# A change to a kernel

A Trainium2 kernel in Tile. Each change is traced through the code before it is run; then its result is given, and at the end why.

## The inputs

From the reference program:

~~~python
D_MODEL = 2048
BATCH = 1
SEQ = 256
DEPTH = 2
N_MIXERS = 2
N_CONV_LAYERS = (DEPTH + 1) // 2
N_DN_LAYERS = DEPTH // 2
CONV_KERNEL = 31
DN_HEAD_K = 128
DN_HEAD_V = 128
DN_NUM_K_HEADS = D_MODEL // DN_HEAD_K
DN_NUM_V_HEADS = 2 * DN_NUM_K_HEADS
DN_KEY_DIM = DN_NUM_K_HEADS * DN_HEAD_K
DN_VALUE_DIM = DN_NUM_V_HEADS * DN_HEAD_V
DN_QKV_DIM = 2 * DN_KEY_DIM + DN_VALUE_DIM
DN_IN_DIM = DN_QKV_DIM + DN_VALUE_DIM + 4 * DN_NUM_V_HEADS
DN_SHORT_CONV = 5
CHUNK = 64
FFN_HIDDEN = ((8 * D_MODEL // 3 + 255) // 256) * 256
RMS_EPS = 1e-6
LN_EPS = 1e-5
kernel_name = "hybrid_conformer_gdn_encoder"
~~~

The reference program's inputs, by name, type and shape:

~~~text
x: float32 [1, 256, 2048]
mix_norm: float32 [2, 2048]
ffn_norm: float32 [2, 2048]
final_norm: float32 [2048]
cv_w_pw1: float32 [1, 2048, 4096]
cv_b_pw1: float32 [1, 4096]
cv_w_dw: float32 [1, 31, 2048]
cv_b_dw: float32 [1, 2048]
cv_ln_g: float32 [1, 2048]
cv_ln_b: float32 [1, 2048]
cv_w_pw2: float32 [1, 2048, 2048]
cv_b_pw2: float32 [1, 2048]
dn_w_in: float32 [1, 2048, 12416]
dn_w_conv: float32 [1, 5, 8192]
dn_a_log: float32 [1, 2, 32]
dn_dt_bias: float32 [1, 2, 32]
dn_norm_w: float32 [1, 128]
dn_w_out: float32 [1, 4096, 2048]
ffn_w_gate_up: float32 [2, 2048, 11264]
ffn_w_down: float32 [2, 5632, 2048]
~~~

## The kernel

This version passes the check below. Parts that the changes do not touch are left out, as marked.

~~~python
from contextlib import ExitStack, nullcontext
import concourse.bass as bass
import concourse.tile as tile
from concourse import mybir
from concourse._compat import with_exitstack
F32 = mybir.dt.float32
F32R = mybir.dt.float32r
AF = mybir.ActivationFunctionType
ALU = mybir.AluOpType
AX = mybir.AxisListType
P = 128
S = 256
D = 2048
KD = D // P
FFN = 5632
KF = FFN // P
NKH = 16
NVH = 32
TAPS = 31
CK = 8
CS = 4
NEG = -1.0e30
PSB = {"lin": 3, "sum": 1, "a": 1, "b": 2, "g": 1}
HP = 550
OUT0 = 26
LAST = 2500
ORDER = "q0 zzz q1 zzzzzzzz q2 v0 q3 zzz v1 q4 v2 q5 zzz v3 q6 v4 q7 zzz v5 v6 zzzz v7 zzzzzzzz".split()
LAG = 6
STEP = 3
CHAIN = 1200
FIRST = 4
SHIFTED = 6
NPE = [5] * 12 + [6, 6, 6, 13]
NPOOL = [11] * 12 + [11, 11, 11, 4]
NDIAG = 16
WP = 800
RAW = 3
HI = 4
XB = 6
FIRSTS = 4
PRE = 4
MORE = 2
PAR = {}
_n = 0
for _name, _w in (
    ("mixn", 2 * KD), ("ffnn", 2 * KD), ("finn", KD), ("bpw1", 2 * KD),
    ("bdw", KD), ("lng", KD), ("lnb", KD), ("bpw2", KD), ("wcv", 64 * 5), ("nw", 1),
    ("alog", 1), ("dtb", 1), ("wdw", KD * TAPS),
):
    PAR[_name] = _n
    _n += _w
NPAR = _n
CST = {}
NRES = PAR["wdw"]
_n = 0
for _name, _w in (
    ("ident", P), ("ones", P), ("le", P), ("ge", P), ("lt", P), ("gt", P), ("maskf", P), ("maskb", P),
    ("sel", 16), ("bmask", 4), ("fm", 1), ("bm", 1), ("sgn", 1), ("mhalf", 1),
    ("eps6", 1), ("eps5", 1),
# ... lines 60 to 62 left out
NCST = _n
def fv(ap, off, *dims):
    return bass.AP(ap.tensor, ap.offset + off, [list(ap.ap[0]), *[list(d) for d in dims]])
class Trunk:
    def __init__(self, ctx, tc, x, par, cst, pw1, pw2, win, wout, gu, dn, out):
# ... lines 68 to 70 left out
        nc = self.nc
        pool = lambda name, **kw: ctx.enter_context(tc.tile_pool(name=name, bufs=1, **kw))
        self.cp = pool("const")
        self.wp = pool("weights")
        self.sp = pool("small")
        self.xp = pool("acts")
        self.ps = pool("psum", space=bass.MemoryType.PSUM)
        self.uid = 0
        self.pending = None
        self.tasks = None
        self.ahead = self.more = None
        self.split_ahead = []
        self.turn = False
        self.parts, self.nsplit = None, 0
        self.cst = self.cp.tile([P, NCST], F32, name="cst_sb")
        self.par = self.cp.tile([P, NRES], F32, name="par_sb")
        self.dram = pool("scratch", space=bass.MemoryType.DRAM)
        self.h_d = self.dram.tile([P, KD, S], F32, name="h_d")
    def new_h(self):
        self.hs = ExitStack()
        hp = self.hs.enter_context(self.tc.tile_pool(name=self.nm("resid"), bufs=1))
        self.h = [hp.tile([P, S], F32, tag=f"h{k}", name=self.nm(f"h{k}")) for k in range(KD)]
    def load_h(self, src, a=0, b=KD):
        for k in range(a, b):
            self.nc.sync.dma_start(self.h[k], src[:, k, :])
    def load_first(self, srcs):
        nc = self.nc
        raws = [self.raw_tile() for _ in range(2 * len(srcs))]
        part = lambda c, a, b: [
            nc.sync.dma_start(raws[c // CK * len(srcs) + i][:, (a + c % CK) * P : (b + c % CK) * P],
                              s[:, (c + a) * P : (c + b) * P]) for i, s in enumerate(srcs)]
        self.load_h(self.x, 0, 1)
        nc.scalar.dma_start(self.par, self.par_d[:, :NRES])
        part(0, 0, CS)
        self.load_h(self.x, 1, CS)
        part(CS, 0, CS)
        self.load_h(self.x, CS, CK)
        part(CK, 0, CK)
        self.load_h(self.x, CK, KD)
        nc.sync.dma_start(self.cst, self.cst_d)
        self.ahead = [raws[: len(srcs)], raws[len(srcs) :]]
    def free_h(self):
        self.hs.close()
    def nm(self, base):
        self.uid += 1
        return f"{base}_{self.uid}"
    def c(self, name, i=0, n=None):
        w = n if n is not None else 1
        return self.cst[:, CST[name] + i : CST[name] + i + w]
    def mat(self, name):
        return self.cst[:, CST[name] : CST[name] + P]
    def p(self, name, i=0):
        return self.par[:, PAR[name] + i : PAR[name] + i + 1]
    def raw_tile(self):
        self.turn = not self.turn
        pool = self.more if self.more is not None and self.turn else self.wp
        return pool.tile([P, CK * P], F32, tag="raw", bufs=RAW, name=self.nm("raw"))
    def raw_weights(self, src, k0, n):
        raw = self.raw_tile()
        self.raw_dma = self.nc.sync.dma_start(raw[:, : n * P], src[:, k0 * P : (k0 + n) * P])
        return raw
    def halves(self, raw, i, n, pool=None):
        nc = self.nc
        r = raw[:, i * P : (i + n) * P]
        self.nsplit += 1
        bufs = XB if pool else HI
        if self.parts is not None and self.nsplit % 3 == 0:
            pool, bufs = self.parts, MORE
        hi, lo = ((pool or self.wp).tile([P, CS * P], F32R, tag=t, bufs=bufs, name=self.nm(t))[:, : n * P] for t in ("hi", "lo"))
        with self.tc.high_priority(WP):
            nc.scalar.copy(hi, r)
            nc.vector.tensor_tensor(lo, r, hi.bitcast(F32), op=ALU.subtract)
        return [(hi[:, x * P : (x + 1) * P], lo[:, x * P : (x + 1) * P]) for x in range(n)]
    def products(self, srcs, kt, acts, wide=False, tags=("lin",), pool=None, order=None):
        nc = self.nc
        order = order or range(kt)
        accs = [self.ps.tile([P, 512], F32, tag=t, bufs=PSB[t], name=self.nm("acc")) for t in tags]
        for k0 in range(0, kt, CK):
            n = min(CK, kt - k0)
            raws = self.ahead.pop(0) if self.ahead else [self.raw_weights(s, k0, n) for s in srcs]
            for i in range(0, n, CS):
                m = min(CS, n - i)
                ws = [self.split_ahead.pop(0) if self.split_ahead else self.halves(r, i, m, pool) for r in raws]
                for x in range(k0 + i, k0 + i + m):
                    k = order[x]
                    a = acts[k]
                    first, last = x == 0, x == kt - 1
                    for acc, w in zip(accs, ws):
                        hi, lo = w[k - k0 - i]
                        if wide:
                            if not first:
                                nc.tensor.matmul(acc[:, S:], lo, a[:, :S], start=False, stop=False)
                            nc.tensor.matmul(acc, hi, a, start=first, stop=last)
                            if first:
                                nc.tensor.matmul(acc[:, S:], lo, a[:, :S], start=False, stop=False)
                        else:
                            nc.tensor.matmul(acc[:, :S], hi, a[:, :S], start=first, stop=False)
                            nc.tensor.matmul(acc[:, :S], hi, a[:, S:], start=False, stop=False)
                            nc.tensor.matmul(acc[:, :S], lo, a[:, :S], start=False, stop=last)
                if self.tasks is not None:
                    self.step()
        if self.pending is not None:
            with self.tc.high_priority(HP):
                self.rstd = self.pending()
            self.pending = None
        return [(acc[:, :S], acc[:, S:]) if wide else acc[:, :S] for acc in accs]
    def spawn(self, task):
        self.tasks.append([self.now, task])
    def step(self):
        self.now += 1
        for t in list(self.tasks):
            if t[0] <= self.now:
                with self.tc.high_priority(CHAIN):
                    n = next(t[1], None)
                if n is None:
                    self.tasks.remove(t)
                else:
                    t[0] = self.now + n
    def linear(self, src, kt, acts, wide=False):
        return self.products([src], kt, acts, wide)[0]
    def split(self, dst, src, eng=None):
        nc = self.nc
        nc.scalar.copy(dst[:, :S], src)
        (eng or nc.vector).tensor_tensor(dst[:, S:], src, dst[:, :S].bitcast(F32), op=ALU.subtract)
    def norm_begin(self):
        self.ss = self.sp.tile([P, S], F32, tag="ss", bufs=2, name=self.nm("ss"))
        self.ss_n = 0
        self.xs = [None] * KD
    def norm_tile(self, k, wname, wi, prep=True, first=None):
# ... lines 200 to 202 left out
        if prep:
            xs = self.xp.tile([P, 2 * S], F32R, tag=f"xs{k}", name=self.nm(f"xs{k}"))
# ... lines 205 to 212 left out
        if self.ss_n:
            sq = (first or self.sp).tile([P, S], F32, tag="m" if first else "sq", bufs=4 if first else 1, name=self.nm("sq"))
        last = not prep and k == KD - 1
# ... lines 216 to 218 left out
        else:
            (nc.vector if last else nc.gpsimd).tensor_tensor(sq, h, h, op=ALU.mult)
        self.rest = sq if last else None
        if last:
            self.warm(AF.Sqrt, self.ss)
        elif self.ss_n:
            (nc.vector if first else nc.gpsimd).tensor_tensor(self.ss, self.ss, sq, op=ALU.add)
        self.ss_n += 1
    def token_sum(self, *ts):
        acc = self.ps.tile([P, S], F32, tag="sum", bufs=PSB["sum"], name=self.nm("tsum"))
        for n, t in enumerate(ts):
            self.nc.tensor.matmul(acc, self.mat("ones"), t, start=(n == 0), stop=(n == len(ts) - 1))
        return acc
    def warm(self, func, after):
        t = self.sp.tile([P, 1], F32, tag="warm", bufs=1, name=self.nm("warm"))
        self.nc.scalar.activation(t, after[:, :1], func)
    def rsqrt(self, src, scale, eps, then=None, out=None):
        nc = self.nc
        r = self.sp.tile([P, S], F32, tag="rstd", bufs=2, name=self.nm("rstd"))
        nc.scalar.activation(r, src, AF.Sqrt, scale=scale, bias=eps)
        if then is not None:
            self.warm(then, r)
        out = r if out is None else out
        nc.vector.reciprocal(out, r)
        return out
    def norm_end(self):
        ss = [self.ss] if self.rest is None else [self.ss, self.rest]
        self.pending = lambda: self.rsqrt(self.token_sum(*ss), 1.0 / D, self.c("eps6"))
    def conv_module(self, next_norm):
        nc, tc, sp = self.nc, self.tc, self.sp
        self.new_h()
        self.load_first([self.pw1[0], self.pw1[KD]])
        with tc.tile_pool(name="conv", bufs=1, reuse_waits="tile") as cv:
            self.norm_begin()
            with tc.high_priority(HP):
                for k in range(KD):
                    self.norm_tile(k, "mixn", 0, first=cv)
            self.norm_end()
            xs = self.xs
            new = lambda tag, bufs: cv.tile([P, S], F32, tag=tag, bufs=bufs, name=self.nm(tag))
            half = TAPS // 2
            wdw = cv.tile([P, KD * TAPS], F32, name="wdw")
            nc.sync.dma_start(wdw, self.par_d[:, NRES:])
            ups = []
            for i in range(4):
                up = cv.tile([P, S + 2 * half], F32, name=f"up{i}")
                nc.gpsimd.memset(up[:, :half], 0.0)
                nc.gpsimd.memset(up[:, half + S :], 0.0)
                ups.append(up)
            us, ds = [], []
            shift = None
            sums = {}
            def add(key, t, n, last):
                if n == 0:
                    tag = "a" if key == "s1" else "sum"
                    sums[key] = self.ps.tile([P, S], F32, tag=tag, bufs=PSB[tag], name=self.nm(key))
                nc.tensor.matmul(sums[key], self.mat("ones"), t, start=(n == 0), stop=last)
            def second(j):
                d = us[j]
                if j < SHIFTED:
                    nc.gpsimd.tensor_tensor(d, d, shift, op=ALU.subtract)
                if j >= FIRST:
                    add("s1", d, j - FIRST, j == KD - 1)
                sq = new("lsq", 2)
                self.sq_done = nc.scalar.activation(sq, d, AF.Square)
                add("s2", sq, j, j == KD - 1)
                ds.append(d)
            for j in range(KD):
                if j == 0:
# ... lines 288 to 290 left out
                rstd = self.rstd
                ta, tg = new("ta", 2), new("tg", 2)
                up = ups[j % 4]
                u = up[:, half : half + S]
# ... lines 295 to 297 left out
                with tc.high_priority(LAST if j == KD - 1 else 0):
                    nc.vector.tensor_tensor(tg, pg, rstd, op=ALU.mult)
                    nc.scalar.activation(tg, tg, AF.Sigmoid, bias=self.p("bpw1", KD + j))
                    nc.vector.scalar_tensor_tensor(u, ta, self.p("bpw1", j), tg, op0=ALU.add, op1=ALU.mult)
                    w = lambda t: wdw[:, j * TAPS + t : j * TAPS + t + 1]
                    x = lambda t: up[:, t : t + S]
                    acc = new(f"a{j}", 1)
                    npe, npool = NPE[j], NPOOL[j]
                    own = None
                    if j == KD - 1:
                        own = self.ps.tile([P, S], F32, tag="b", bufs=PSB["b"], name=self.nm("own"))
                    diags = []
                    for t in range(2, 2 + npe):
                        g = cv.tile([P, P], F32, tag="diag", bufs=NDIAG, name=self.nm("diag"))
                        nc.scalar.activation(g, self.mat("ident"), AF.Copy, scale=w(t))
                        diags.append(g)
                    r = [self.ps.tile([P, S], F32, tag=g, bufs=PSB[g], name=self.nm("r")) for g in ("b", "g")]
                    for n, g in enumerate(diags):
                        nc.tensor.matmul(r[0], g, x(2 + n), start=(n == 0), stop=(n == npe - 1))
                    if j < SHIFTED:
                        nc.scalar.activation(r[1], x(1), AF.Copy, scale=w(1))
                    else:
                        nc.vector.scalar_tensor_tensor(r[1], x(1), w(1), shift, op0=ALU.mult, op1=ALU.subtract)
                    nc.scalar.activation(acc, x(0), AF.Identity, scale=w(0), bias=self.p("bdw", j))
                    for t in range(2 + npe, 2 + npe + npool):
                        m = new("m", 4)
                        scaled = nc.scalar.activation(m, x(t), AF.Copy, scale=w(t))
                        nc.gpsimd.tensor_tensor(acc, acc, m, op=ALU.add)
                    rs = (own, r[1]) if own else r
                    for n, t in enumerate(range(2 + npe + npool, TAPS)):
                        o = rs[n % 2]
                        if n == 0 and own:
                            nc.vector.tensor_scalar(o, x(t), w(t), None, op0=ALU.mult)
                        else:
                            nc.vector.scalar_tensor_tensor(o, x(t), w(t), o, op0=ALU.mult, op1=ALU.add)
                    if own:
                        self.more = cv
                        with tc.issue_after(self.raw_dma.ins):
                            raws = [self.raw_weights(self.pw2[c], 0, CK) for c in range(FIRSTS)]
                        pre = [None] * FIRSTS
                        def highs(c):
                            r = raws[c][:, : CS * P]
                            hi, lo = (cv.tile([P, CS * P], F32R, tag=t, bufs=XB, name=self.nm(t)) for t in ("hi", "lo"))
                            nc.scalar.copy(hi, r)
                            pre[c] = (r, hi, lo)
                        def weights(c, after):
                            r, hi, lo = pre[c]
                            with tc.issue_after(after.ins):
                                nc.vector.tensor_tensor(lo, r, hi.bitcast(F32), op=ALU.subtract)
                            pre[c] = [(hi[:, x * P : (x + 1) * P], lo[:, x * P : (x + 1) * P]) for x in range(CS)]
                        with tc.issue_after(scaled.ins):
                            for c in range(PRE):
                                highs(c)
                    if own:
                        part = new("part", 1)
                        nc.vector.tensor_copy(part, own)
                        for o in (r[1], r[0]):
                            t = nc.vector.tensor_tensor(part, o, part, op=ALU.add)
                        weights(0, t)
                        t = nc.vector.tensor_tensor(acc, acc, part, op=ALU.add)
                        weights(1, t)
                        weights(2, t)
                    else:
                        for o in r:
                            nc.vector.tensor_tensor(acc, acc, o, op=ALU.add)
                us.append(acc)
                if j < FIRST:
                    add("s1", acc, j, j == FIRST - 1)
                if j == KD - 1:
                    self.warm(AF.Sqrt, tg)
                if j == FIRST - 1:
                    shift = new("shift", 1)
                    nc.scalar.activation(shift, sums["s1"], AF.Copy, scale=1.0 / (FIRST * P))
                    for i in range(FIRST):
                        second(i)
                elif j >= FIRST:
                    second(j)
            dm, dq, var = new("dm", 1), new("dq", 1), new("var", 1)
            lr, ml = (self.ps.tile([P, S], F32, tag="b", bufs=PSB["b"], name=self.nm("ln")) for _ in range(2))
            order = range(KD)
            ys = [cv.tile([P, 2 * S], F32R, tag=f"y{j}", name=self.nm("y")) for j in order]
            with tc.high_priority(HP), tc.manual_schedule(engines={mybir.EngineType.DVE, mybir.EngineType.Activation}):
                nc.vector.tensor_scalar(dm, sums["s1"], 1.0 / D, None, op0=ALU.mult)
                nc.scalar.activation(dq, sums["s1"], AF.Square, scale=1.0 / D)
                known = nc.vector.scalar_tensor_tensor(var, sums["s2"], 1.0 / D, dq, op0=ALU.mult, op1=ALU.subtract)
                rt = self.sp.tile([P, S], F32, tag="rstd", bufs=2, name=self.nm("rstd"))
                nc.scalar.activation(rt, var, AF.Sqrt, scale=1.0, bias=self.c("eps5"))
                self.warm(AF.Silu, rt)
                nc.vector.reciprocal(lr, rt)
                nc.vector.tensor_tensor(ml, dm, lr, op=ALU.mult)
                for n in range(KD + 4):
                    if n < KD:
                        nc.vector.tensor_tensor(ds[n], ds[n], lr, op=ALU.mult)
                    if 0 <= n - 1 < KD:
                        d = ds[n - 1]
                        ml_done = nc.vector.tensor_tensor(d, d, ml, op=ALU.subtract)
                        ml_done = ml_done if n < 5 else ml_kept
                        ml_kept = ml_done
                        nc.scalar.activation(d, d, AF.Silu, scale=self.p("lng", n - 1), bias=self.p("lnb", n - 1))
                    if 0 <= n - 2 < KD:
                        nc.scalar.copy(ys[n - 2][:, :S], ds[n - 2])
                    if 0 <= n - 4 < KD:
                        y = ys[n - 4]
                        nc.vector.tensor_tensor(y[:, S:], ds[n - 4], y[:, :S].bitcast(F32), op=ALU.subtract)
            self.norm_begin()
            weights(3, known)
            with tc.issue_after(ml_done.ins):
                self.ahead, self.split_ahead = [raws], pre[:PRE]
                first = self.products(self.pw2[:FIRSTS], KD, ys, wide=True, tags=("lin", "lin", "lin", "g", "a")[:FIRSTS], pool=cv, order=order)
            self.more = None
            self.turn = False
            for j in range(KD):
                a0, a1 = first[j] if j < FIRSTS else self.linear(self.pw2[j], KD, ys, wide=True)
                nc.vector.scalar_tensor_tensor(
                    self.h[j], a0, self.p("bpw2", j), self.h[j], op0=ALU.add, op1=ALU.add)
                nc.vector.tensor_tensor(self.h[j], a1, self.h[j], op=ALU.add)
                self.norm_tile(j, *next_norm)
            self.norm_end()
    def ffn(self, layer, next_norm, prep=True, store=False):
        nc, tc, sp = self.nc, self.tc, self.sp
        xs = self.xs
        with tc.tile_pool(name=f"ffn{layer}", bufs=1, reuse_waits="tile") as fp:
            hid = []
            for j in range(KF):
                self.more = fp if j > 1 else None
                new = lambda tag: fp.tile([P, S], F32, tag=tag, bufs=2, name=self.nm(tag))
                g0, g1 = self.linear(self.gu[layer, j], KD, xs, wide=True)
                rstd = self.rstd
                tg, tu, hf = new("tg"), new("tu"), new("hf")
                nc.scalar.copy(tg, g1)
                nc.vector.tensor_tensor(tg, g0, tg, op=ALU.add)
                nc.vector.tensor_tensor(tg, tg, rstd, op=ALU.mult)
                nc.scalar.activation(tg, tg, AF.Silu)
                nc.gpsimd.tensor_tensor(tg, tg, rstd, op=ALU.mult)
                u0, u1 = self.linear(self.gu[layer, KF + j], KD, xs, wide=True)
                nc.scalar.copy(tu, u1)
                nc.vector.tensor_tensor(tu, u0, tu, op=ALU.add)
                nc.vector.tensor_tensor(hf, tu, tg, op=ALU.mult)
                hs = fp.tile([P, 2 * S], F32R, tag=f"hs{j}", name=self.nm("hs"))
                self.split(hs, hf)
                hid.append(hs)
            self.norm_begin()
            for j in range(KD):
                for acc in self.linear(self.dn[layer, j], KF, hid, wide=True):
                    nc.vector.tensor_tensor(self.h[j], acc, self.h[j], op=ALU.add)
                if store:
                    nc.sync.dma_start(self.h_d[:, j, :], self.h[j])
                self.norm_tile(j, *next_norm, prep=prep)
            self.more = None
            self.norm_end()
    def deltanet(self, next_norm):
# ... lines 449 to 451 left out
        self.c_d = dram.tile([NVH, 2 * S], F32, name="c_d")
        self.a_d = [dram.tile([P, 1024], F32, name=f"a_d{v}") for v in range(NVH)]
        self.z_d = [dram.tile([P, S], F32, name=f"z_d{v}") for v in range(NVH)]
        self.y_d = [dram.tile([P, S], F32, name=f"y_d{v}") for v in range(NVH)]
        G = NKH // 2
        with (tc.tile_pool(name="dn0", bufs=1, reuse_waits="tile") as d0,
              tc.tile_pool(name="dn1", bufs=1, reuse_waits="tile") as d1):
# ... lines 459 to 462 left out
            self.v, self.gated, self.inv, self.rt, self.heads_done = {}, 0, {}, {}, [False] * G
            xd = {}
            for what in ORDER:
                n = int(what[1:]) if what[0] in "qv" else 0
                if what[0] == "q":
                    self.dn_qk(n, xd)
                elif what[0] == "v":
                    for i in range(4 * n, 4 * n + 4):
# ... lines 471 to 481 left out
        with (tc.tile_pool(name="out0", bufs=1, reuse_waits="tile") as o0,
              tc.tile_pool(name="out1", bufs=1, reuse_waits="tile") as o1):
            ys = []
            for v in range(NVH):
                y = o0.tile([P, S], F32, tag="y", bufs=4, name=self.nm("y"))
                nc.sync.dma_start(y, self.y_d[v])
                t = (o0 if v < OUT0 else o1).tile([P, 2 * S], F32R, tag=f"ys{v}", name=self.nm("ys"))
                self.split(t, y)
                ys.append(t)
            self.norm_begin()
            first = self.products(self.wout[:3], NVH, ys, wide=True, tags=("lin", "lin", "lin"))
            for j in range(KD):
                for acc in first[j] if j < 3 else self.linear(self.wout[j], NVH, ys, wide=True):
                    nc.vector.tensor_tensor(self.h[j], acc, self.h[j], op=ALU.add)
                self.norm_tile(j, *next_norm)
            self.norm_end()
    DN = {
        "t": (S, 2), "u": (S, 2), "th": (S, 2), "s2": (S, 3), "qk": (S, 4), "sq": (S, 2), "kk": (4 * P, 1), "kq": (4 * P, 1),
        "cb": (2 * S, 2), "e": (768, 2), "am": (1024, 2), "ar": (1024, 2), "zr": (S, 4), "xd": (16 * P, 2),
        "w0": (1024, 1), "pd": (1024, 1), "F": (256, 1), "pb": (16 * P, 2), "z32": (8 * P, 1), "z64": (8 * P, 1), "bl": (8 * 64, 1),
        "w1s": (S, 2), "w2s": (S, 2), "rx": (S, 2), "ot": (S, 4), "on": (S, 2), "v": (S, 6),
        "stk": (1024, 1), "tri": (1024, 1), "na": (1, 1), "nwh": (1, 1), "dg": (128, 1), "cr": (64, 1),
        "os": (8, 2), "rt": (24, 4), "rs": (S, 1),
    }
    EARLY = {"stk", "tri", "z32", "z64", "bl", "xd", "w0", "pd", "F", "cb", "e", "am", "kk", "kq", "qk", "rs", "sq"}
    def d(self, tag, rows=P):
        n, bufs = self.DN[tag]
        pool = self.d0 if tag in self.EARLY else self.d1
        return pool.tile([rows, n], F32, tag=tag, bufs=bufs, name=self.nm(tag))
    def pst(self, tag, rows=P):
        n, bufs = S if tag in ("b", "sum") else 4 * P, PSB[tag]
        return self.ps.tile([rows, n], F32, tag=tag, bufs=bufs, name=self.nm("ps" + tag))
# ... lines 514 to 516 left out
        self.S, self.T = self.d("stk"), self.d("tri")
# ... lines 518 to 527 left out
    def dn_gates(self):
        nc = self.nc
        V = nc.vector
        acc = self.linear(self.win[96], KD, self.xs)
        y, e, r, s, m, q = self.d("t"), self.d("u"), self.d("th"), self.d("s2"), self.d("th"), self.d("s2")
        V.tensor_tensor(y, acc, self.rstd, op=ALU.mult)
        V.tensor_scalar(y, y, self.c("sgn"), self.p("dtb"), op0=ALU.mult, op1=ALU.add)
        V.scalar_tensor_tensor(e, y, -1.0, y, op0=ALU.mult, op1=ALU.max)
        nc.scalar.activation(e, e, AF.Exp, scale=-1.0)
        V.tensor_scalar(m, y, 0.0, None, op0=ALU.max)
        V.tensor_scalar(r, e, 2.0, None, op0=ALU.add)
# ... lines 539 to 548 left out
        for b in range(2):
            nc.tensor.transpose(tp[:, b * P : (b + 1) * P], m[:, b * P : (b + 1) * P], self.mat("ident"))
        gt = self.d("v")
        nc.scalar.copy(gt, tp)
        gt = gt.rearrange("p (b r) -> p b r", b=2)
        mats = (self.mat("le"), self.mat("ge"))
        ct = self.pst("b")
        for d in range(2):
            c0 = 64 + 32 * d
            for b in range(2):
                nc.tensor.matmul(ct[:, 64 * d + 32 * b : 64 * d + 32 * b + 32], mats[d], gt[:, b, c0 : c0 + 32],
                                 start=True, stop=True)
            nc.tensor.matmul(ct[:, 128 + 32 * d : 160 + 32 * d], self.mat("lt" if d else "gt"),
# ... lines 562 to 579 left out
        acc = self.linear(self.win[n], KD, self.xs)
        t, u = self.d("t"), self.d("u")
        w = lambda i: self.p("wcv", n * 5 + i)
        nc.vector.tensor_tensor(t, acc, self.rstd, op=ALU.mult)
        nc.scalar.activation(u, t, AF.Copy, scale=w(2))
# ... lines 585 to 590 left out
    def silu2(self, u, tag):
        nc = self.nc
        th, s2 = self.d("th"), self.d(tag)
        nc.scalar.activation(th, u, AF.Tanh, scale=0.5)
        nc.vector.scalar_tensor_tensor(s2, th, 1.0, u, op0=ALU.add, op1=ALU.mult)
        return s2
    def dn_qk(self, g, xd):
        nc = self.nc
        act, sqs = [], []
        self.spawn(self.dn_norm(g, act, sqs, xd))
        for r in range(4):
            s2 = self.short_conv((r % 2) * NKH + 2 * g + r // 2)
            sq = self.d("sq")
            nc.scalar.activation(sq, s2, AF.Square)
            act.append(s2)
            sqs.append((self.now, sq))
    def dn_norm(self, g, act, sqs, xd):
        nc = self.nc
        ss = None
# ... lines 610 to 638 left out
    def dn_front(self, g, qk, xds):
        nc = self.nc
        xd = xds[g] = self.d("xd")
        for h in range(2):
# ... lines 643 to 655 left out
            for w in range(2):
# ... lines 657 to 679 left out
                nc.sync.dma_start(self.a_d[v], a)
    def dn_fill(self, x, xd):
        while self.filled:
            yield 1
        self.filled = x == 1
        for q in range(4):
            pr = slice(32 * q, 32 * q + 32)
            for d in range(2):
                blocks = fv(xd[pr], d * 8 * P + 32 * q, (2 * P, 4), (P, 2), (1, 32))
                self.nc.scalar.activation(fv(self.S[pr], 32 * (16 * x + 2 * d), (128, 4), (32, 2), (1, 32)), blocks, AF.Copy, scale=-1.0)
            yield 1
    def dn_lanes(self, inv):
        nc = self.nc
        V, S, T = nc.vector, self.S, self.T
# ... lines 694 to 696 left out
        def turned(dst, src):
            for a in range(0, 32, 8):
                nc.scalar.activation(nt(dst, a, 8), tr(src, a, 8), AF.Copy, scale=bm)
# ... lines 700 to 705 left out
        at = lambda r, c: c * 32 + r
        R = S
        V.tensor_copy(fv(T, at(0, 1), (66, 16)), fv(L, at(0, 1), (66, 16)))
        F = self.d("F")
# ... lines 710 to 720 left out
        for s in (4, 8, 16):
            for p in range(16 // s):
                b = 2 * s * p
                F = self.d("F")
# ... lines 725 to 750 left out
    def dn_inverse(self, x, xd, tt, tb):
        nc = self.nc
        V, A = nc.vector, nc.scalar
        z32, z64, bl, pb = self.z32, self.z64, self.bl, self.pb[x]
        rows = lambda a, n: slice(32 * a, 32 * (a + n))
        copy = lambda dst, src: A.copy(dst, src)
# ... lines 757 to 770 left out
        def each(lhs, rhs, n, es=range(8)):
            o = self.pst("a")
            for m, e in enumerate(es):
                nc.tensor.matmul(o[:, m * n : (m + 1) * n], lhs[:, e * P : (e + 1) * P], rhs(e), start=True, stop=True)
            return o
# ... lines 776 to 789 left out
        for d in range(2):
            r = rows(2 * d, 2)
            A.copy(blocks(z64, r, 64 * (1 - d), 64), fv(o[r], 0, (64, 8), (1, 64)))
        yield STEP
        for h in range(2):
            o = each(z64, lambda e: fv(pb, (4 * (e // 2) + e % 2) * P + 64, (2 * P - 64, 2), (1, 64)), P, range(4 * h, 4 * h + 4))
            for d in range(2):
                r = rows(2 * d, 2)
                V.tensor_copy(pbv(r, d, 64 * (1 - d), 64, 2 * h, 2), fv(o[r], 64 * d, (2 * P, 2), (P, 2), (1, 64)))
            yield STEP
    def dn_heads(self, g):
        nc = self.nc
        blk = lambda t, m: t[:, m * P : (m + 1) * P]
        while g not in self.inv or (g and not self.heads_done[g - 1]) or any(4 * g + i not in self.v for i in range(4)):
            yield 1
        pb, rt = self.inv.pop(g), self.rt.pop(g)
        ot, os = [None] * 4, self.d("os")
        def two(terms):
            o = self.pst("b")
            for b, (l, r) in enumerate(terms):
                nc.tensor.matmul(blk(o, b), l, r, start=True, stop=True)
            return o
        def head(i):
            v = self.v.pop(4 * g + i)
            inv = lambda m: blk(pb, 4 * i + m)
            ar = self.d("ar")
            nc.sync.dma_start(ar, self.a_d[4 * g + i])
            w1, w2, rx = self.d("w1s"), self.d("w2s"), self.d("rx")
            nc.scalar.copy(w1, two(((inv(0), blk(v, 0)), (inv(3), blk(v, 1)))))
            yield
            o = two(((blk(ar, 7), blk(w1, 1)), (blk(ar, 6), blk(w1, 0))))
            nc.vector.tensor_tensor(rx, v, o[:, :S], op=ALU.subtract)
            yield
            nc.scalar.copy(w2, two(((inv(2), blk(rx, 0)), (inv(1), blk(rx, 1)))))
            yield
            fa, ba, fb, bb = blk(w1, 0), blk(w2, 0), blk(w2, 1), blk(w1, 1)
            o = self.pst("b")
            for b, terms in ((0, ((1, fa), (3, ba), (5, bb))), (1, ((0, fa), (2, fb), (4, bb)))):
                for n, (l, r) in enumerate(terms):
                    nc.tensor.matmul(blk(o, b), blk(ar, l), r, start=(n == 0), stop=(n == 2))
            t = self.d("ot")
            nc.scalar.copy(t, o[:, :S])
            for b in range(2):
                nc.scalar.activation(blk(o, b), blk(t, b), AF.Square, accum_out=os[:, 2 * i + b : 2 * i + b + 1])
            ot[i] = t
            yield
        for h in range(2):
            for _ in zip(head(2 * h), head(2 * h + 1)):
                yield STEP
        self.heads_done[g] = True
        osv, rq = fv(os, 0, (4, 2), (2, 2), (1, 2)), fv(rt, 8, (2, 2), (0, 2), (4, 2))
        nc.vector.tensor_tensor(osv, osv, rq, op=ALU.mult)
        nc.vector.tensor_tensor(osv, osv, rq, op=ALU.mult)
        nc.vector.tensor_scalar(os, os, P ** -2.0, self.c("eps6"), op0=ALU.mult, op1=ALU.add)
        nc.gpsimd.tensor_tensor(os, os, self.c("mhalf").broadcast_to([P, 8]), op=ALU.pow)
        nc.vector.tensor_tensor(osv, osv, rq, op=ALU.mult)
        for i in range(4):
            for b in range(2):
                nc.scalar.activation(blk(ot[i], b), blk(ot[i], b), AF.Copy, scale=os[:, 2 * i + b : 2 * i + b + 1])
        zs = []
        for i in range(4):
            while self.gated <= 4 * g + i:
                yield 1
            zs.append(self.d("zr"))
            nc.sync.dma_start(zs[i], self.z_d[4 * g + i])
        yield STEP + 1
        for i in range(4):
            tp = self.pst("b")
            for b in range(2):
                nc.tensor.transpose(blk(tp, b), blk(ot[i], b), self.mat("ident"))
            on = self.d("on")
            nc.scalar.activation(on, tp, AF.Copy, scale=self.nwh)
            z = zs[i]
            nc.vector.tensor_tensor(z, on, z, op=ALU.mult)
            nc.sync.dma_start(self.y_d[4 * g + i], z)
            yield 1
    def dn_v(self, n):
        self.spawn(self.dn_turn(n, self.short_conv(2 * NKH + n), self.now + LAG))
    def dn_turn(self, n, s2, at):
        nc = self.nc
        while self.now < at or n // 4 not in self.rt:
            yield 1
        tp = self.pst("g")
        for b in range(2):
            nc.tensor.transpose(tp[:, b * P : (b + 1) * P], s2[:, b * P : (b + 1) * P], self.mat("ident"))
        v, rt = self.d("v"), self.rt[n // 4]
        for b in range(2):
            c = slice(b * P, (b + 1) * P)
            i = 16 + 4 * b + n % 4 // 2 * 2 + 1
            nc.scalar.activation(v[:, c], tp[:, c], AF.Copy, scale=rt[:, i : i + 1])
        self.v[n] = v
    def dn_gate(self, n):
        nc = self.nc
        acc = self.linear(self.win[64 + n], KD, self.xs)
        z = self.d("t")
        nc.vector.tensor_tensor(z, acc, self.rstd, op=ALU.mult)
        nc.sync.dma_start(self.z_d[n], self.silu2(z, "s2"))
    def finish(self):
        nc = self.nc
        for k in range(KD):
            nc.scalar.activation(self.h[k], self.h[k], AF.Copy, scale=self.p("finn", k))
        own = self.ps.tile([P, S], F32, tag="b", bufs=PSB["b"], name=self.nm("own"))
        ss = [self.ss, self.rest]
        self.rsqrt(self.token_sum(*ss), 1.0 / D, self.c("eps6"), None, own)
        rstd = self.sp.tile([P, S], F32, tag="rstd", bufs=2, name=self.nm("rstd"))
        nc.scalar.copy(rstd, own)
        for k in range(KD):
            o = self.h[k]
            if k % 4 == 1:
                nc.gpsimd.tensor_tensor(o, o, rstd, op=ALU.mult)
            else:
                nc.vector.tensor_tensor(o, o, own, op=ALU.mult)
            (nc.sync if k % 2 else nc.scalar).dma_start(self.out[:, k, :], o)
        self.free_h()
@with_exitstack
def trunk_kernel(ctx: ExitStack, tc: tile.TileContext, x, par, cst, pw1, pw2, win, wout, gu, dn, out):
    t = Trunk(ctx, tc, x, par, cst, pw1, pw2, win, wout, gu, dn, out)
    t.conv_module(("ffnn", 0))
    t.ffn(0, ("mixn", KD), store=True)
    t.deltanet(("ffnn", KD))
    t.ffn(1, ("finn", 0), prep=False)
    t.finish()
def constants():
# ... lines 913 to 915 left out
    a, b = i[:, None], i[None, :]
    put = lambda name, v: c.__setitem__((slice(None), slice(CST[name], CST[name] + v.shape[1])), v)
    put("ident", (a == b) * np.float32(1))
    put("ones", np.ones((P, P), np.float32))
    put("le", (a <= b) * np.float32(1))
    put("ge", (a >= b) * np.float32(1))
# ... lines 922 to 930 left out
    put("sel", np.tile(np.eye(4, dtype=np.float32).reshape(1, 16), (P, 1)))
# ... lines 932 to 962 left out
def kernel(**inputs):
# ... lines 964 to 968 left out
    args = [
        nc.dram_tensor(f"in_{n}", a.shape, mybir.dt.from_np(a.dtype), kind="ExternalInput").ap()
        for n, a in arrays.items()
    ]
    args.append(nc.dram_tensor("out_0", (P, KD, S), F32, kind="ExternalOutput").ap())
# ... lines 974 to 979 left out
~~~

## The check

Each version is built for the chip and then run in the instruction-level simulator with its race detector on. The run must end, and the outputs must be finite and agree with the reference within bounds. A version can fail by a data race, a semaphore race, a deadlock, NaN or inf, wrong values, a read of memory that it has not written, or a refusal by the build. The simulator fills memory that was never written with NaN and refuses most reads of bytes that still belong to an earlier tile. Tile gives a tile its slot at its first write; tiles of one tag take their slots in the order in which the code first writes them, while other ready work may be reordered; a deadlock over slots is found when the kernel is built.

## Change 1, to the kernel above

~~~diff
--- before.py
+++ after.py
@@ -30,15 +30,16 @@
 CHAIN = 1200
 FIRST = 4
 SHIFTED = 6
-NPE = [5] * 12 + [6, 6, 6, 13]
-NPOOL = [11] * 12 + [11, 11, 11, 4]
+NPE = [5] * 12 + [6, 6, 6, 12]
+NPOOL = [11] * 12 + [11, 11, 11, 6]
 NDIAG = 16
 WP = 800
 RAW = 3
 HI = 4
-XB = 6
-FIRSTS = 4
-PRE = 4
+XB = 7
+FIRSTS = 5
+PRE = 5
+FILL = 0
 MORE = 2
 PAR = {}
 _n = 0
@@ -80,6 +81,7 @@
         self.tasks = None
         self.ahead = self.more = None
         self.split_ahead = []
+        self.more_raw = RAW
         self.turn = False
         self.parts, self.nsplit = None, 0
         self.cst = self.cp.tile([P, NCST], F32, name="cst_sb")
@@ -124,7 +126,7 @@
     def raw_tile(self):
         self.turn = not self.turn
         pool = self.more if self.more is not None and self.turn else self.wp
-        return pool.tile([P, CK * P], F32, tag="raw", bufs=RAW, name=self.nm("raw"))
+        return pool.tile([P, CK * P], F32, tag="raw", bufs=self.more_raw if pool is self.more else RAW, name=self.nm("raw"))
     def raw_weights(self, src, k0, n):
         raw = self.raw_tile()
         self.raw_dma = self.nc.sync.dma_start(raw[:, : n * P], src[:, k0 * P : (k0 + n) * P])
@@ -272,7 +274,7 @@
                 if n == 0:
                     tag = "a" if key == "s1" else "sum"
                     sums[key] = self.ps.tile([P, S], F32, tag=tag, bufs=PSB[tag], name=self.nm(key))
-                nc.tensor.matmul(sums[key], self.mat("ones"), t, start=(n == 0), stop=last)
+                self.summed = nc.tensor.matmul(sums[key], self.mat("ones"), t, start=(n == 0), stop=last)
             def second(j):
                 d = us[j]
                 if j < SHIFTED:
@@ -331,7 +333,7 @@
                         else:
                             nc.vector.scalar_tensor_tensor(o, x(t), w(t), o, op0=ALU.mult, op1=ALU.add)
                     if own:
-                        self.more = cv
+                        self.more, self.turn, self.more_raw = cv, True, 2
                         with tc.issue_after(self.raw_dma.ins):
                             raws = [self.raw_weights(self.pw2[c], 0, CK) for c in range(FIRSTS)]
                         pre = [None] * FIRSTS
@@ -340,31 +342,29 @@
                             hi, lo = (cv.tile([P, CS * P], F32R, tag=t, bufs=XB, name=self.nm(t)) for t in ("hi", "lo"))
                             nc.scalar.copy(hi, r)
                             pre[c] = (r, hi, lo)
-                        def weights(c, after):
+                        def weights(c, after=None):
                             r, hi, lo = pre[c]
-                            with tc.issue_after(after.ins):
+                            with tc.issue_after(after.ins) if after else nullcontext():
                                 nc.vector.tensor_tensor(lo, r, hi.bitcast(F32), op=ALU.subtract)
                             pre[c] = [(hi[:, x * P : (x + 1) * P], lo[:, x * P : (x + 1) * P]) for x in range(CS)]
                         with tc.issue_after(scaled.ins):
+                            self.warm(AF.Sqrt, m)
                             for c in range(PRE):
                                 highs(c)
                     if own:
                         part = new("part", 1)
                         nc.vector.tensor_copy(part, own)
                         for o in (r[1], r[0]):
-                            t = nc.vector.tensor_tensor(part, o, part, op=ALU.add)
+                            nc.vector.tensor_tensor(part, o, part, op=ALU.add)
+                        t = nc.vector.tensor_tensor(acc, acc, part, op=ALU.add)
                         weights(0, t)
-                        t = nc.vector.tensor_tensor(acc, acc, part, op=ALU.add)
                         weights(1, t)
-                        weights(2, t)
                     else:
                         for o in r:
                             nc.vector.tensor_tensor(acc, acc, o, op=ALU.add)
                 us.append(acc)
                 if j < FIRST:
                     add("s1", acc, j, j == FIRST - 1)
-                if j == KD - 1:
-                    self.warm(AF.Sqrt, tg)
                 if j == FIRST - 1:
                     shift = new("shift", 1)
                     nc.scalar.activation(shift, sums["s1"], AF.Copy, scale=1.0 / (FIRST * P))
@@ -385,26 +385,32 @@
                 self.warm(AF.Silu, rt)
                 nc.vector.reciprocal(lr, rt)
                 nc.vector.tensor_tensor(ml, dm, lr, op=ALU.mult)
-                for n in range(KD + 4):
+                mul = lambda n: n < KD and nc.vector.tensor_tensor(ds[n], ds[n], lr, op=ALU.mult)
+                def sub(n):
                     if n < KD:
-                        nc.vector.tensor_tensor(ds[n], ds[n], lr, op=ALU.mult)
-                    if 0 <= n - 1 < KD:
-                        d = ds[n - 1]
-                        ml_done = nc.vector.tensor_tensor(d, d, ml, op=ALU.subtract)
-                        ml_done = ml_done if n < 5 else ml_kept
-                        ml_kept = ml_done
-                        nc.scalar.activation(d, d, AF.Silu, scale=self.p("lng", n - 1), bias=self.p("lnb", n - 1))
-                    if 0 <= n - 2 < KD:
-                        nc.scalar.copy(ys[n - 2][:, :S], ds[n - 2])
-                    if 0 <= n - 4 < KD:
-                        y = ys[n - 4]
-                        nc.vector.tensor_tensor(y[:, S:], ds[n - 4], y[:, :S].bitcast(F32), op=ALU.subtract)
+                        self.begun = nc.vector.tensor_tensor(ds[n], ds[n], ml, op=ALU.subtract)
+                        nc.scalar.activation(ds[n], ds[n], AF.Silu, scale=self.p("lng", n), bias=self.p("lnb", n))
+                        nc.scalar.copy(ys[n][:, :S], ds[n])
+                def low(n):
+                    nc.vector.tensor_tensor(ys[n][:, S:], ds[n], ys[n][:, :S].bitcast(F32), op=ALU.subtract)
+                mul(0)
+                sub(0)
+                weights(3)
+                mul(1)
+                low(0)
+                sub(1)
+                weights(4)
+                begun = self.begun
+                for n in range(1, KD):
+                    mul(n + 1)
+                    low(n)
+                    sub(n + 1)
             self.norm_begin()
-            weights(3, known)
-            with tc.issue_after(ml_done.ins):
+            weights(2, known)
+            with tc.issue_after(begun.ins):
                 self.ahead, self.split_ahead = [raws], pre[:PRE]
                 first = self.products(self.pw2[:FIRSTS], KD, ys, wide=True, tags=("lin", "lin", "lin", "g", "a")[:FIRSTS], pool=cv, order=order)
-            self.more = None
+            self.more, self.more_raw = None, RAW
             self.turn = False
             for j in range(KD):
                 a0, a1 = first[j] if j < FIRSTS else self.linear(self.pw2[j], KD, ys, wide=True)
@@ -497,7 +503,7 @@
             self.norm_end()
     DN = {
         "t": (S, 2), "u": (S, 2), "th": (S, 2), "s2": (S, 3), "qk": (S, 4), "sq": (S, 2), "kk": (4 * P, 1), "kq": (4 * P, 1),
-        "cb": (2 * S, 2), "e": (768, 2), "am": (1024, 2), "ar": (1024, 2), "zr": (S, 4), "xd": (16 * P, 2),
+        "cb": (2 * S, 2), "e": (768, 2), "am": (1024, 2), "ar": (1024, 2), "zr": (S, 1), "xd": (16 * P, 2),
         "w0": (1024, 1), "pd": (1024, 1), "F": (256, 1), "pb": (16 * P, 2), "z32": (8 * P, 1), "z64": (8 * P, 1), "bl": (8 * 64, 1),
         "w1s": (S, 2), "w2s": (S, 2), "rx": (S, 2), "ot": (S, 4), "on": (S, 2), "v": (S, 6),
         "stk": (1024, 1), "tri": (1024, 1), "na": (1, 1), "nwh": (1, 1), "dg": (128, 1), "cr": (64, 1),
@@ -846,20 +852,17 @@
         for i in range(4):
             for b in range(2):
                 nc.scalar.activation(blk(ot[i], b), blk(ot[i], b), AF.Copy, scale=os[:, 2 * i + b : 2 * i + b + 1])
-        zs = []
+        yield STEP + 1
         for i in range(4):
             while self.gated <= 4 * g + i:
                 yield 1
-            zs.append(self.d("zr"))
-            nc.sync.dma_start(zs[i], self.z_d[4 * g + i])
-        yield STEP + 1
-        for i in range(4):
             tp = self.pst("b")
             for b in range(2):
                 nc.tensor.transpose(blk(tp, b), blk(ot[i], b), self.mat("ident"))
             on = self.d("on")
             nc.scalar.activation(on, tp, AF.Copy, scale=self.nwh)
-            z = zs[i]
+            z = self.d("zr")
+            nc.sync.dma_start(z, self.z_d[4 * g + i])
             nc.vector.tensor_tensor(z, on, z, op=ALU.mult)
             nc.sync.dma_start(self.y_d[4 * g + i], z)
             yield 1
~~~

### Trace

1. Hunks, in the diff's order.
 - Constants: `NPE[15]` 13→12, `NPOOL[15]` 4→6, `XB` 6→7, `FIRSTS` and `PRE` 4→5, `FILL` unused.
 - `__init__` and `raw_tile`: new `more_raw`, the `bufs` of tag `raw` in the pool `self.more`.
 - `add`: the last matmul is kept in `self.summed`, which no printed line reads.
 - Channel 15: `self.more, self.turn, self.more_raw = cv, True, 2`; five raws and five `hi`/`lo` pairs; `weights` may take no `after`; the Sqrt warm-up moves and reads `m`.
 - Partial sums: `weights(0)` and `weights(1)` follow the sum into `acc`; `weights(2)` leaves.
 - Manual schedule: rewritten as `mul`, `sub`, `low`, with `weights(3)` and `weights(4)` inside.
 - After it: `weights(2, known)`, `issue_after(begun.ins)`, and `more_raw` reset to `RAW`.
 - `zr` 4→1 buffers; in `dn_heads` the z load moves into the output loop.

2. Taps of channel 15. Diags take t = 2..13 (12 of `NDIAG` 16), the pool loop t = 14..19, and the vector loop t = 20..30, which is 11 taps. With taps 0 and 1 that is 2+12+6+11 = 31. In the vector loop `n == 0` writes `own` by `tensor_scalar` before any accumulation into it, so `own` is never read unwritten. `m` in the warm-up is the last tile of the pool loop and was written by `scaled`.

3. Space in `cv`. `hi` and `lo` grow by one slot each, 128·4·4 = 2048 bytes apiece, so +4096. `raw` goes from 3 slots to 2 of 1024·4 = 4096 bytes, so −4096. The net is zero, and the deltanet pool shrinks by 3·1024 bytes. No overflow arises here.

4. PSUM. `tags` is now all five: `lin` ×3, `g`, `a`. Each accumulator is [128, 512] fp32 = 2048 bytes, one bank. The `g` bank held `r[1]`, last read into `part`; the `a` bank held `s1`, last read by `dm` and `dq`. Tile orders the new first write after those readers, and none of them depends on `products`. That closes.

5. Names and the manual schedule. `nullcontext` is imported. `mul(16)` is False and `sub(16)` does nothing, so the loop to n = 15 stays in bounds. Each `low(n)` follows `sub(n)`, which wrote `ys[n][:, :S]`: `low(0)` comes after `sub(0)`, and `low(15)` after the `sub(15)` of trip 14. `known`, `begun` and `ml` exist before use. The `lo` first writes come in the order 0, 1, 3, 4, 2; with seven slots all five fit, and `pre[2]` is a list of pairs before `split_ahead` is consumed. Nothing fails here.

6. Raw slots, first round. The question is which pools the five tiles take. `turn` starts True and `raw_tile` flips it first, so c0..c4 get False, True, False, True, False: `wp`, `cv`, `wp`, `cv`, `wp`. That is three in `wp` (`RAW` = 3) and two in `cv` (`more_raw` = 2). It fits, and `turn` ends False.

7. Raw slots, second round. `kt` is 16 and `CK` is 8, so `products` has trips k0 = 0 and k0 = 8. The first pops `self.ahead`. The second runs `[self.raw_weights(s, k0, n) for s in srcs]` over five sources with `self.more` still `cv`, since the reset comes after `products`. `turn` flips to True, False, True, False, True: c0, c2 and c4 take `cv`, c1 and c3 take `wp`. So three second-round tiles go to `cv`, which has two slots of this tag. Its tiles in order are A1, A3 (first round), then B0, B2, B4.

8. Can B4 get a slot? B0 and B2 take the slots of A1 and A3, which the first round's `halves(r, 4, 4)` releases. B4 then needs B0 or B2 to be released. Each is read by `halves` at i = 0 and again at i = 4, so its release needs the i = 4 `hi` copy and `lo` subtract.

9. Does that i = 4 copy run before B4 is read? `ws = [... self.halves(r, i, m, pool) for r in raws]` at i = 0 covers B0..B4, and only then does i = 4 start. All these `hi` tiles have tag `hi` in `cv`, since `pool=cv`; `self.parts` is None from the constructor and no printed line sets it before this stage. First writes of one tag go in code order, so `hi`(B4, 0) comes before `hi`(B0, 4). `hi`(B4, 0) reads B4 and needs its DMA; the DMA needs a slot; the slot needs B0 or B2 released; that needs `hi`(B0, 4) or `hi`(B2, 4), which come after `hi`(B4, 0). The cycle closes. Seven `hi` slots do not help, because order is what binds, and a priority cannot change it.

10. Cross-check with the old counts. Four sources alternate evenly, so each round puts two tiles in `cv` against three slots. An odd count of five shifts the parity, giving three against two. The old version has no such cycle, so the count does not conflict with it passing.

11. `zr` with one slot. Each turn writes z by DMA, multiplies and stores; the next turn's load waits for that store, and nothing earlier waits on the later one. The `while self.gated` guard stays before the load of `z_d`. The lines that advance `gated` are left out, so nothing is claimed about them.

12. Weighing. Steps 2 to 5 close, and step 11 shows no fault. The slot cycle of steps 7 to 9 rests on printed lines only and holds on every schedule, because it comes from the tag order rather than from timing. It belongs to slot assignment, so it should show when the kernel is built, before any simulated access. The forecast is a deadlock over the `raw` slots in `cv`.

Verdict before the run: it deadlocks (chance of passing: 6 in 100).

### Result

The version deadlocked.

~~~text
DeadlockException: Deadlock detected!
Tile raw_826_3971 (needed by I-3972, InstDMACopy from kernel.py::132) is waiting for a slot of tag 'raw' of pool 'conv' (bufs=2); all of that tag's slots are held by raw_822_3963, raw_824_3967.
Tile acc_856_4131 (needed by I-4138, InstMatmult from kernel.py::165) is waiting for a slot of tag 'lin' of pool 'psum' (bufs=3); all of that tag's slots are held by acc_807_3858, acc_808_3859, acc_809_3860.
Tile raw_875_4219 (needed by I-4220, InstDMACopy from kernel.py::132) is waiting for a slot of tag 'raw' of pool 'weights' (bufs=3); all of that tag's slots are held by raw_823_3965, raw_825_3969, raw_870_4193.
Tile hi_871_4195 (needed by I-4197, InstTensorCopy from kernel.py::143) is waiting for a slot of tag 'hi' of pool 'weights' (bufs=4); all of that tag's slots are held by hi_858_4134, hi_860_4146, hi_863_4160, hi_865_4172.
If the tiles on a line above must be live at the same time, raise bufs= for their tag or give some of them another tag.
  line 977, in kernel: with tile.TileContext(nc, schedule_with_timeline_sim=True) as tc:
~~~

## Trying a fix

Steps 7 to 9 found this cycle. `raw_826_3971` is B4, `raw_822_3963` and `raw_824_3967` are B0 and B2, in `conv` with `bufs=2`. The weights line's `raw_823_3965` and `raw_825_3969` are B1 and B3; its other waits lie downstream. Round two needs the first round's parity.

~~~diff
--- before.py
+++ after.py
@@ -409,5 +409,5 @@
             weights(2, known)
             with tc.issue_after(begun.ins):
-                self.ahead, self.split_ahead = [raws], pre[:PRE]
+                self.ahead, self.split_ahead, self.turn = [raws], pre[:PRE], True
                 first = self.products(self.pw2[:FIRSTS], KD, ys, wide=True, tags=("lin", "lin", "lin", "g", "a")[:FIRSTS], pool=cv, order=order)
             self.more, self.more_raw = None, RAW
~~~

The k0 = 0 trip pops `ahead` and flips nothing, so B0 to B4 now take `wp`, `cv`, `wp`, `cv`, `wp`: three tiles for `RAW` = 3 and two for `more_raw` = 2. Each waits only for a first-round tile, released by its own i = 4 halves. No byte is added, and `turn` is still reset afterwards. The remaining risk is a space total, race or value fault that the deadlock hid, since most of the change has not yet run. Chance of passing: 85 in 100.

The patched version stopped with an error in the simulator.

~~~text
AssertionError: Valid range for Sqrt on the Scalar Engine is [0.0, 3.32306998946229e35], got -0.008608924
~~~

### A second try, on top of the first

The first try's cause held: the build no longer deadlocks, and a second fault that the slot cycle hid now shows. The message names a Sqrt on the Scalar Engine given -0.008608924, but no line. The change moved the channel 15 warm-up and made it `self.warm(AF.Sqrt, m)`, which takes the root of `m[:, :1]`. That tile is `x(19)` times `w(19)`, a signed convolution product with nothing to keep it at or above zero. The old call read `tg`, a Sigmoid output, never negative. The repair must supply a non-negative operand at the new place: `tg` is written before `u`, only read afterwards, and still live there. The other printed Sqrt inputs are sums of squares or a variance plus `eps5`, and the `Silu` warm-up reads a root, so none shares the slip.

~~~diff
--- before.py
+++ after.py
@@ -349,5 +349,5 @@
                             pre[c] = [(hi[:, x * P : (x + 1) * P], lo[:, x * P : (x + 1) * P]) for x in range(CS)]
                         with tc.issue_after(scaled.ins):
-                            self.warm(AF.Sqrt, m)
+                            self.warm(AF.Sqrt, tg)
                             for c in range(PRE):
                                 highs(c)
~~~

Sigmoid gives `tg` values from 0 to 1, inside the Sqrt range, and the warm-up stays behind `scaled` through `issue_after`. It reads a finished tile of channel 15 after which no further `tg` tile is taken in `cv`, so no slot or cycle is added and the space is unchanged. What remains is a race or value fault in the rewritten schedule or in the `zr` loads, which the early stop hid; both trace as sound. Chance of passing: 88 in 100.

The patched version passed the check.

The run confirms that no slot cycle remains and that the Sqrt input is in range; the patched version was not run on a chip. The patch cures both faults. The second repair changes only what the warm-up reads, whose output tile no printed line uses, so it brings the Sqrt input into the range that the simulator enforces and alters no printed result. It gives up only the warm-up's read of `m`, which is `tg` again at the new place; five sources, the slot counts and the new schedule stay. The one-slot `zr` passed with the rest, but no run tested it alone.

## Why change 1 failed

The deciding rule is the one the check states for Tile: tiles of one tag are first written in code order. A slot holder whose last reader comes later in the order of `hi` than the waiter's first reader therefore cannot leave before the waiter has a slot. When that is true of every holder, as it is of B0 and B2, the build deadlocks. Before the change, four sources put two tiles of each round in `conv`, against three slots.

The second fault has its own rule, which the simulator's message states: a Sqrt on the Scalar Engine takes inputs from 0.0 to 3.32306998946229e35. A warm-up is held to it like any other activation, although no printed line reads its output tile. Its operand must therefore lie in that range, as well as be written. Before the change it was the Sigmoid output `tg`.

On a chip. The build stops while the instructions are being ordered, so no program exists and nothing reaches a chip.

The trace in hindsight. Steps 7 to 9 decided the deadlock: step 7 counts three second-round tiles for two `conv` slots, and steps 8 and 9 close the cycle.

Step 2 asked of `m` in the warm-up whether it had been written, which holds, but not which values it can take. That is where the second fault lay, and it showed once the build finished.

Step 11 left open how `gated` advances, in lines left out. The patched version keeps the one-slot `zr` and the moved load and passed, which agrees with that step but does not test it alone.

To carry over. When a change alters the number of tiles per round, or a pool's `bufs`, while an alternating flag picks between two pools, run the flag through the second round too and compare each pool's tiles with its `bufs`. Where they do not fit, ask whether every holder's last reader comes after the waiter's first reader in the order of another tag. When a warm-up call gets a new operand, check the range of its values as well as whether it is written.
